# A change to a kernel

A Trainium2 kernel in Tile. Each change is traced through the code before it is run; then its result is given, and at the end why.

## The inputs

From the reference program:

~~~python
D_MODEL = 1024
BATCH = 1
SEQ = 2048
DEPTH = 1
GRID_W = 64
MEM_TOKENS = 256
MLSTM_HEADS = 4
MLSTM_QK_DIM = 64
MLSTM_V_DIM = 128
MLSTM_CHUNK = 64
MLSTM_CONV = 5
NA_HEADS = 8
NA_HEAD_DIM = 32
NA_WIN_ROWS = 8
NA_WIN_COLS = 16
MEM_HEADS = 4
MEM_HEAD_DIM = 64
N_BRANCH = 3
D_FF = 4 * D_MODEL
EPS = 1e-6
MLSTM_QK_W = MLSTM_HEADS * MLSTM_QK_DIM
MLSTM_V_W = MLSTM_HEADS * MLSTM_V_DIM
NA_W = NA_HEADS * NA_HEAD_DIM
MEM_W = MEM_HEADS * MEM_HEAD_DIM
IN_SPLITS = (2 * MLSTM_QK_W, MLSTM_V_W, MLSTM_V_W, 2 * MLSTM_HEADS, 2 * MLSTM_HEADS,
             3 * NA_W, MEM_W, N_BRANCH * D_MODEL)
D_IN = sum(IN_SPLITS)
kernel_name = 'hybrid_mlstm_natten_memxattn_block'
_drawn_inputs = setup_inputs
def setup_inputs(seed: int = 0) -> dict:
    key = jax.random.key(seed)
    ks = jax.random.split(key, 24)
    nrm = lambda k, shape, scale: jax.random.normal(k, shape, jnp.float32) * scale
    gain = lambda k, shape: 1.0 + 0.1 * jax.random.normal(k, shape, jnp.float32)
    L = DEPTH
    f_bias = (jnp.linspace(3.0, 6.0, MLSTM_HEADS, dtype=jnp.float32)[None, None, :]
              + nrm(ks[8], (L, 2, MLSTM_HEADS), 0.1))
    return {
        'x': nrm(ks[0], (BATCH, SEQ, D_MODEL), 1.0),
        'mem': nrm(ks[1], (BATCH, MEM_TOKENS, D_MODEL), 1.0),
        'g_mix': gain(ks[2], (L, D_MODEL)),
        'w_in': nrm(ks[3], (L, D_MODEL, D_IN), D_MODEL ** -0.5),
        'conv_w': nrm(ks[4], (L, MLSTM_CONV, 2 * MLSTM_QK_W), MLSTM_CONV ** -0.5),
        'conv_b': nrm(ks[5], (L, 2 * MLSTM_QK_W), 0.02),
        'b_igate': nrm(ks[6], (L, 2, MLSTM_HEADS), 0.1),
        'b_fgate': f_bias,
        'g_mlstm': gain(ks[7], (L, MLSTM_V_W)),
        'w_proj_mlstm': nrm(ks[9], (L, MLSTM_V_W, D_MODEL), MLSTM_V_W ** -0.5),
        'g_na_q': gain(ks[10], (L, NA_HEAD_DIM)),
        'g_na_k': gain(ks[11], (L, NA_HEAD_DIM)),
        'rpb': nrm(ks[12], (L, NA_HEADS, 2 * NA_WIN_ROWS - 1, 2 * NA_WIN_COLS - 1), 0.1),
        'w_proj_na': nrm(ks[13], (L, NA_W, D_MODEL), NA_W ** -0.5),
        'g_mem': gain(ks[14], (L, D_MODEL)),
        'w_mem_kv': nrm(ks[15], (L, D_MODEL, 2 * MEM_W), D_MODEL ** -0.5),
        'g_mem_q': gain(ks[16], (L, MEM_HEAD_DIM)),
        'g_mem_k': gain(ks[17], (L, MEM_HEAD_DIM)),
        'w_proj_mem': nrm(ks[18], (L, MEM_W, D_MODEL), MEM_W ** -0.5),
        'w_out': nrm(ks[19], (L, D_MODEL, D_MODEL), D_MODEL ** -0.5),
        'g_ffn': gain(ks[20], (L, D_MODEL)),
        'w_up': nrm(ks[21], (L, D_MODEL, D_FF), D_MODEL ** -0.5),
        'w_down': nrm(ks[22], (L, D_FF, D_MODEL), D_FF ** -0.5),
    }
def setup_inputs(seed=0):
    import zlib
    import numpy as np
    out = dict(_drawn_inputs(seed))
    spreads = {}
    factors = {'conv_b': 32.004,
     'b_igate': 64.0,
     'g_na_q': 6.629,
     'g_na_k': 6.582,
     'rpb': 28.737,
     'g_mem': 6.754,
     'g_mem_q': 8.0,
     'g_mem_k': 8.0,
     'g_mlstm': 7.255}
    for name, (base, spread) in spreads.items():
        noise = np.random.default_rng([zlib.crc32(name.encode()), seed]).standard_normal(out[name].shape)
        drawn = base * np.exp(spread * noise) if base else spread * noise
        out[name] = __import__('jax').numpy.asarray(drawn.astype(out[name].dtype))
    for name, factor in factors.items():
        out[name] = (out[name] * factor).astype(out[name].dtype)
    return out
~~~

## The kernel

This version passes the check below. Parts that the changes do not touch are left out, as marked.

~~~python
import numpy as np
import concourse.bass as bass
from concourse import mybir
F32 = mybir.dt.float32
F32R = mybir.dt.float32r
BF16 = mybir.dt.bfloat16
AF = mybir.ActivationFunctionType
ALU = mybir.AluOpType
AX = mybir.AxisListType
PSUM = bass.MemoryType.PSUM
DRAM = bass.MemoryType.DRAM
D = 1024
S = 2048
TB = 512
LOW = 200
LATER = 60
TICKS_2, START_2 = 4, 20
EV = {1: 2, 2: 2, 3: 9}
XT = 2
POOL_W = 4
LATER_3 = 6
STORE = 'sync'
ORDER_0 = (2, 3, 0, 1)
WSP, WRAW, AHEAD = 5, 3, 5
NB = S // TB
EPS = 1e-6
NEG = -1e30
FF = 4096
ROWS, GW = 32, 64
GATES_1 = [2, 3]
GATES_2 = [1, 0]
SPILL = [0, 1]
NA_RATE = {0: 1, 1: 1, 2: 1, 3: 2}
def units(g):
    def navm(w):
        return [(np.concatenate([w[q:q + 256, 2064:2576], w[q:q + 256, 1536:1552]], axis=1)
                 .reshape(2, 128, 528).transpose(1, 0, 2), 2) for q in range(0, 1024, 256)]
    def ch(w):
        return [(w[:, c:c + 128].reshape(8, 128, 128).transpose(1, 0, 2), 8) for c in range(0, w.shape[1], 128)]
    def tok(w):
        return [(w[q:q + 256, c:c + 512].reshape(2, 128, 512).transpose(1, 0, 2), 2)
                for c in range(0, w.shape[1], 512) for q in range(0, w.shape[0], 256)]
# ... lines 43 to 51 left out
def unit_index():
    shapes = dict(w_in=(D, 5648), w_mem_kv=(D, 512), w_proj_mlstm=(512, D), w_proj_na=(256, D),
                  w_proj_mem=(256, D), w_out=(D, D), w_up=(D, FF), w_down=(FF, D))
    out, n = {}, 0
    for name, us in units({k: np.zeros(v, np.int8) for k, v in shapes.items()}).items():
        out[name] = [(n + i, nk) for i, (_, nk) in enumerate(us)]
        n += len(us)
    return out
class Body:
    def __init__(self, tc, a):
        self.tc, self.nc, self.a = tc, tc.nc, a
        self.n = self.nw = 0
        self.streams, self.qkq, self.memq, self.aux_end = [], [], [], False
        self.na_ready, self.na_end, self.na_rate, self.tk = [], False, 1, 0
        self.jobs = []
        self.wplan, self.wready = self.plan(), []
    def t(self, tag, shape, bufs, dt=F32):
        self.n += 1
        return self.p_a.tile(list(shape), dt, name=f"{tag}_{self.n}", tag=tag, bufs=bufs)
    def ev(self):
        return self.t("ev", [128, 512], self.ev_bufs)
    def store(self, dst, src):
        getattr(self.nc, STORE).dma_start(dst, src)
    def ps(self, tag, shape=(128, 512)):
        self.n += 1
        return self.p_ps.tile(list(shape), F32, name=f"{tag}_{self.n}", tag=tag, padded_shape=[128, 512] if len(shape) == 2 else None)
    def tick(self):
        f = self.jobs.pop(0) if self.jobs else None
        if f:
            f()
        for g in list(self.streams):
            try:
                next(g)
            except StopIteration:
                self.streams.remove(g)
        self.tk = (self.tk + 1) % 4
    def drain(self):
        while self.streams:
            self.tick()
    def unit_stream(self, q, lanes):
        live = [None] * len(lanes)
        while q or any(live) or not self.aux_end:
            for i, ticks in enumerate(lanes):
                if self.tk not in ticks:
                    continue
                while live[i] or q:
# ... lines 98 to 101 left out
                    except StopIteration:
                        live[i] = None
            yield
    def plan(self):
        u = unit_index()
        out = list(u["w_mem_kv"])
        for b in range(NB):
            for n in ("naqk", "qk", "navm", "v"):
                out += u[n]
            if b in GATES_1:
                out += u["gate"]
            out += u["o"]
        for g in GATES_2:
            out += u["gate"]
        return out + (2 * (u["proj"] + u["w_out"]) + u["mlp"]) * (NB // 2)
    def fetch(self):
# ... lines 118 to 120 left out
        raw = self.p_w.tile([128, 1056], F32, name=f"wr_{self.n}", tag="wraw", bufs=WRAW)
        w = self.p_w.tile([128, 2, 1056], F32R, name=f"ws_{self.n}", tag="wsp", bufs=WSP)
# ... lines 123 to 125 left out
        nc.sync.dma_start(raw, self.a["w_units"][i] if i < first else self.a["w_navm"][i - first])
        prio = self.tc.cur_priority
        self.tc.cur_priority = prio + LATER
        nc.scalar.activation(w[:, 0], raw, AF.Copy)
        self.nw += 1
        eng = nc.gpsimd if self.nw % POOL_W == 0 else nc.vector
        eng.tensor_tensor(w[:, 1], raw, w[:, 0].bitcast(F32), ALU.subtract)
        self.tc.cur_priority -= LATER
        self.wready.append(w.rearrange("p l (k c) -> p l k c", k=nk))
    def take(self, n=4):
        while len(self.wready) < n + AHEAD and self.wplan:
            self.fetch()
        w, self.wready = self.wready[:n], self.wready[n:]
        return w
    def mm3(self, out, lhs, rhs, first, last):
        mm = self.nc.tensor.matmul
        mm(out, lhs[0], rhs[0], start=first, stop=False)
        mm(out, lhs[0], rhs[1], start=False, stop=False)
        mm(out, lhs[1], rhs[0], start=False, stop=last)
    def run(self):
        tc = self.tc
        with tc.tile_pool(name="c", bufs=1) as self.p_c, \
             tc.tile_pool(name="dr", bufs=1, space=DRAM) as self.p_d, \
             tc.tile_pool(name="w", bufs=1) as self.p_w:
            with tc.manual_schedule(engines={mybir.EngineType.PE}):
                self.phases()
    def psum(self, fn, **bufs):
        with self.tc.tile_pool(name="ps" + fn.__name__, bufs=1, space=PSUM) as pool:
            self.p_ps = PsPool(pool, bufs)
            fn()
    def phases(self):
# ... lines 157 to 159 left out
        with tc.tile_pool(name="h", bufs=1) as self.p_h:
            with tc.tile_pool(name="x", bufs=1) as self.p_x, \
                 tc.tile_pool(name="p1", bufs=1) as self.p_a:
                self.ev_bufs = EV[1]
                self.psum(self.phase_1, mm=2, tr=3, mx=3)
            with tc.tile_pool(name="p2", bufs=1) as self.p_a:
                self.ev_bufs = EV[2]
                self.psum(self.phase_2, mm=2, pn=2, mx=4)
            with tc.tile_pool(name="p3", bufs=1) as self.p_a:
                self.ev_bufs = EV[3]
                self.psum(self.phase_3, mm=5, tr=3)
        self.debug()
    def debug(self):
        for k, ap in self.a.items():
            if k.startswith("dbg_"):
                src = self.scr[k[4:]]
                if isinstance(src, list):
                    for i, s in enumerate(src):
                        self.nc.sync.dma_start(ap[i], s)
                else:
                    self.nc.sync.dma_start(ap, src)
    def consts(self):
        nc, a = self.nc, self.a
        ct = lambda name, shape, dt=F32: self.p_c.tile(shape, dt, name=name)
        self.ident = ct("ident", [128, 128])
        nc.vector.memset(self.ident, 0.0)
        nc.gpsimd.affine_select(out=self.ident, in_=self.ident, compare_op=ALU.not_equal, fill=1.0,
                                base=0, pattern=[[-1, 128]], channel_multiplier=1)
        self.mhalf = ct("mhalf", [128, 16])
        nc.vector.memset(self.mhalf, -0.5)
        self.gbc = ct("gbc", [128, D])
    def scratch(self):
        d = lambda name, shape, dt=F32: self.p_d.tile(shape, dt, name=name)
        self.scr = dict(
            qk=d("s_qk", [128, 4, S]),
            v=[d(f"s_v{b}", [TB, 512]) for b in range(NB)],
            og=[d(f"s_o{b}", [TB, 512]) for b in range(NB)],
            gate=[d(f"s_g{b}", [24, 128, TB]) for b in range(NB)],
            qs=d("s_qs", [128, 8, 2, 2, 2, 128]),
            ks=d("s_ks", [128, 2, 2, S]),
            vna=d("s_vna", [2, ROWS, 40, 256]),
            hf=[d(f"s_hf{c}", [128, 512]) for c in range(S // 128)],
            hna=d("s_hna", [128, 2, 2, S]),
            hmem=d("s_hmem", [128, 2, 2, S]),
            ig=d("s_ig", [8, S]),
            fg=d("s_fg", [8, S]),
            lf=d("s_lf", [8, S]),
            w=[[d(f"s_w{i}{b}", [4, TB]) for b in range(NB)] for i in range(2)],
            hm=[d(f"s_hm{b}", [128, 2, 4, TB]) for b in range(NB)],
            hT={b: d(f"s_hT{b}", [128, 2, 8, TB]) for b in SPILL},
        )
    def rstd(self, ss, n, tag):
        nc = self.nc
        k = ss.shape[1]
        self.n += 1
        r = self.p_c.tile([128, k], F32, name=f"rs_{self.n}", tag="rs" + tag, bufs=4)
        nc.gpsimd.tensor_scalar(r, ss, 1.0 / n, EPS, ALU.mult, ALU.add)
        nc.gpsimd.tensor_tensor(r, r, self.mhalf[:, :k], ALU.pow)
        return r
    def small(self, k, tag):
        self.n += 1
        return self.p_c.tile([128, k], F32, name=f"sm_{self.n}", tag=f"sm{tag}{k}", bufs=12)
    def prep(self, xt, gbc, out, junk):
        nc = self.nc
        ss = self.small(1, "x")
        nc.scalar.activation(junk, xt, AF.Square, accum_out=ss)
        r = self.rstd(ss, D, "x")
        nc.vector.scalar_tensor_tensor(out, xt, r, gbc, ALU.mult, ALU.mult)
    def trans_part(self, xh, dst, t, g):
        nc = self.nc
        p = self.ps("tr", (128, 4, 128))
        for j in range(4):
            nc.tensor.transpose(p[:, j], xh[:, j * 128:(j + 1) * 128], self.ident)
        hi = dst[:, 0, 4 * g:4 * g + 4, t * 128:(t + 1) * 128]
        lo = dst[:, 1, 4 * g:4 * g + 4, t * 128:(t + 1) * 128]
        nc.scalar.activation(hi, p, AF.Copy)
        nc.vector.tensor_tensor(lo, p, hi.bitcast(F32), ALU.subtract)
    def trans(self, xh, dst, t, later=0):
        jobs = [lambda g=g: self.trans_part(xh[:, g * 512:g * 512 + 512], dst, t, g) for g in range(2)]
        if later:
            self.jobs += [None] * (later - len(self.jobs) - 1) + jobs
        else:
            for f in jobs:
                f()
    def load_norm(self, src, gbc, gsrc=None):
        self.n += 1
        xt = self.p_x.tile([128, D], F32, name=f"xt_{self.n}", tag="xt", bufs=XT)
        self.nc.sync.dma_start(xt, src)
        if gsrc:
            self.nc.sync.dma_start(gbc, gsrc)
        junk = self.p_x.tile([128, D], BF16, name=f"xq_{self.n}", tag="xq", bufs=1)
        self.prep(xt, gbc, xt, junk)
        return xt
    def phase_1(self):
        nc, a = self.nc, self.a
        p_a = self.p_a
        self.xorder = [(0, t) for t in ORDER_0] + [(b, t) for b in range(1, NB) for t in range(4)]
        self.xhs = []
        self.hT = self.p_h.tile([128, 2, 8, TB], F32R, name="hT", tag="hT", bufs=1)
        self.streams = [self.unit_stream(self.qkq, [(1,)]), self.unit_stream(self.memq, [(0, 2)]), self.na_stream()]
        self.mem_setup()
        self.bif = p_a.tile([16, 1], F32, name="bif")
        nc.sync.dma_start(self.bif, a["b_if"])
        cw = p_a.tile([128, 4, 6], F32, name="cw")
        nc.sync.dma_start(cw, a["conv_wb"])
        self.cw = p_a.tile([128, 4, 6], F32, name="cws")
        nc.vector.tensor_scalar(self.cw[:, 0:2], cw[:, 0:2], 1.0 / 16, None, ALU.mult)
        nc.vector.tensor_scalar(self.cw[:, 2:4], cw[:, 2:4], 0.5, None, ALU.mult)
        self.halo = p_a.tile([128, 4, 4], F32, name="halo")
        nc.vector.memset(self.halo, 0.0)
        gna = p_a.tile([128, 2], F32, name="gna_raw")
        nc.sync.dma_start(gna, a["g_na"])
        self.gna = p_a.tile([128, 2], F32, name="gna")
        nc.vector.tensor_scalar(self.gna[:, 0:1], gna[:, 0:1], 32 ** -0.5, None, ALU.mult)
        nc.vector.tensor_copy(self.gna[:, 1:2], gna[:, 1:2])
        for b in range(NB):
            self.na_rate = NA_RATE[b]
            self.block_a(b)
        self.aux_end = self.na_end = True
        self.drain()
    def prep_x(self):
        if self.xorder:
            b, t = self.xorder.pop(0)
            r0 = b * TB + t * 128
            self.xhs.append((self.load_norm(self.a["x"][r0:r0 + 128], self.gbc), t))
    def trans_x(self, later=1):
        if self.xhs:
            xh, t = self.xhs.pop(0)
            self.trans(xh, self.hT, t, later)
    def lhs_tok(self, hT, k, t):
        sl = slice(t * 128, (t + 1) * 128)
        return hT[:, 0, k, sl], hT[:, 1, k, sl]
    def tok_group(self, lhsT, w, t, cols=slice(0, 512), every=2):
        p = self.ps("mm")[:, :cols.stop - cols.start]
        for k in range(8):
            wk = w[k // 2]
            self.mm3(p, self.lhs_tok(lhsT, k, t), (wk[:, 0, k % 2, cols], wk[:, 1, k % 2, cols]), k == 0, k == 7)
            if k % every == every - 1:
                self.tick()
        return p
    def ch_group(self, w, rhs, ks=range(8)):
        p = self.ps("mm")
        for k in ks:
            self.mm3(p, (w[:, 0, k], w[:, 1, k]), (rhs[:, 0, k], rhs[:, 1, k]), k == ks[0], k == ks[-1])
            if k % 2:
                self.tick()
        return p
    def block_a(self, b):
        nc, a = self.nc, self.a
        hT = self.hT
        w = self.take(4)
        for i, t in enumerate(ORDER_0 if b == 0 else range(4)):
            if i == 0 or b == 0 and i < 3:
                self.trans_x()
                self.prep_x()
            p = self.tok_group(hT, w, t)
            z = self.t("zna", [128, 512], 3)
            nc.scalar.activation(z, p, AF.Copy)
            self.qkq.append(self.na_qk(b, t, z.rearrange("p (a b) -> p a b", b=32)))
        if b in SPILL:
            self.store(self.scr["hT"][b], hT.bitcast(F32))
        for c in range(4):
            self.conv(b, c, self.ch_group(self.take(1)[0], hT))
        w = self.take(4)
        zif = self.t("zif", [128, 4, 16], 1)
        for t in range(4):
            p = self.tok_group(hT, w, t, slice(0, 256), 4)
            s = self.ev()[:, 0:256]
            nc.scalar.activation(s, p, AF.Copy)
            for half in range(2):
                for r in range(2):
                    p0 = r * 64 + half * 24
                    self.store(self.scr["vna"][half, 8 * b + 2 * t + r], s[p0:p0 + 40])
            p = self.tok_group(hT, w, t, slice(256, 528), 4)
            z = self.t("zm", [128, 256], 4)
            nc.vector.tensor_copy(z, p[:, 0:256])
            nc.scalar.activation(zif[:, t], p[:, 256:272], AF.Copy)
            self.memq.append(self.mem_unit(b, t, z))
        for g in {0: [0], 1: [1, 2], 2: [3, 4], 3: [5, 6, 7]}[b]:
            self.na_ready.append(g)
        self.jobs += [None, None, lambda: self.if_rows(b, zif)]
        w = self.take(4)
        for t in range(4):
            p = self.tok_group(hT, w, t)
            s = self.ev()
            nc.scalar.activation(s, p, AF.Copy)
            self.store(self.scr["v"][b][t * 128:(t + 1) * 128], s)
        if b in GATES_1:
            for j in range(24):
                self.gate(b, j)
        w = self.take(4)
        for t in range(4):
            if t:
                self.trans_x()
            self.prep_x()
            p = self.tok_group(hT, w, t)
            s = self.ev()
            nc.scalar.activation(s, p, AF.Tanh, scale=0.5)
            self.store(self.scr["og"][b][t * 128:(t + 1) * 128], s)
            if b == NB - 1:
                ts = slice(t * 128, (t + 1) * 128)
                nc.sync.dma_start(hT[:, :, :, ts].bitcast(F32), self.scr["hT"][GATES_2[0]][:, :, :, ts])
    def if_rows(self, b, zif):
        nc = self.nc
        p = self.ps("tr", (128, 4, 128))
        for t in range(4):
            nc.tensor.transpose(p[0:16, t], zif[:, t], self.ident)
        s = self.ev()
        nc.scalar.activation(s[0:16], p[0:16].rearrange("p a b -> p (a b)"), AF.Identity, bias=self.bif)
        for j, name in enumerate(("ig", "fg")):
            self.store(self.scr[name][:, b * TB:(b + 1) * TB], s[8 * j:8 * j + 8])
    def gate(self, b, j):
        p = self.ch_group(self.take(1)[0], self.hT)
        s = self.ev()
        self.nc.scalar.activation(s, p, AF.Tanh, scale=0.5)
        self.store(self.scr["gate"][b][j], s)
    def late_gates(self, more):
        while self.gq and more():
            b, j = self.gq.pop(0)
            if j == 0 and b != GATES_2[0]:
                for k in range(0, 8, 2):
                    self.nc.sync.dma_start(self.hT[:, :, k:k + 2].bitcast(F32), self.scr["hT"][b][:, :, k:k + 2])
                for _ in range(TICKS_2):
                    self.tick()
            self.gate(b, j)
    def phase_2(self):
        nc, a = self.nc, self.a
        self.ml_consts()
        self.ml_logsig()
        self.streams = [self.ml_stream()]
        self.gq = [(b, j) for b in GATES_2 for j in range(24)]
        self.late_gates(lambda: self.streams)
        self.drain()
    def ml_stream(self):
        for _ in range(START_2):
            yield
        dirs = [list(range(16)), list(range(15, -1, -1))]
        live = [[], []]
        when = {0: [(2, 0)], 1: [(1, 1), (2, 1), (0, 1)], 2: [(3, 0), (1, 2)], 3: [(1, 3)]}
        d = 0
        while any(dirs) or any(live[0]) or any(live[1]):
            c = dirs[d].pop(0) if dirs[d] else None
            if c is not None and c % 4 == (0, 3)[d]:
                self.ml_block(d, c // 4)
            live[d] = [None if c is None else self.ml_chunk(d, c)] + live[d][:3]
            for tick in range(4):
                for age, _ in when[tick]:
                    if age < len(live[d]) and live[d][age]:
                        next(live[d][age], None)
                yield
            if len(live[d]) == 4:
                live[d][3] = None
            d = 1 - d
    def conv(self, b, c, p):
        nc = self.nc
        last = b == NB - 1
        n = TB + 2 if last else TB
        self.n += 1
        z = self.p_a.tile([128, TB + 6], F32, name=f"cz_{self.n}", tag="cz", bufs=2)
        nc.vector.tensor_copy(z[:, 0:4], self.halo[:, c])
        nc.scalar.activation(z[:, 4:4 + TB], p, AF.Copy)
        if last:
            nc.vector.memset(z[:, 4 + TB:], 0.0)
        else:
            nc.vector.tensor_copy(self.halo[:, c], z[:, TB:TB + 4])
        prio = self.tc.cur_priority
        self.tc.cur_priority = prio + LOW
        y = self.p_a.tile([128, TB + 2], F32, name=f"cy_{self.n}", tag="cy", bufs=2)[:, :n]
        nc.vector.tensor_scalar(y, z[:, 0:n], self.cw[:, c, 0:1], self.cw[:, c, 5:6], ALU.mult, ALU.add)
        for k in range(1, 5):
            nc.vector.scalar_tensor_tensor(y, z[:, k:k + n], self.cw[:, c, k:k + 1], y, ALU.mult, ALU.add)
        th = self.p_a.tile([128, TB + 2], F32, name=f"ct_{self.n}", tag="cy", bufs=2)[:, :n]
        nc.scalar.activation(th, y, AF.Tanh, scale=8.0 if c < 2 else 1.0)
        nc.vector.scalar_tensor_tensor(y, th, 1.0, y, ALU.add, ALU.mult)
        j0 = 2 if b == 0 else 0
        t0 = b * TB - 2
        self.store(self.scr["qk"][:, c, t0 + j0:t0 + n], y[:, j0:n])
        self.tc.cur_priority -= LOW
    def ml_consts(self):
        nc, p = self.nc, self.p_a
        t = lambda name, shape, dt=F32: p.tile(shape, dt, name=name)
# ... lines 441 to 468 left out
    def row(self, tag, shape, bufs=2):
        self.n += 1
        return self.p_a.tile(list(shape), F32, name=f"{tag}_{self.n}", tag=tag, bufs=bufs)
    def quarters(self):
        x = self.ev()
        return [x[:, i * 128:i * 128 + 128] for i in range(4)]
    def ml_logsig(self):
        nc = self.nc
        view = lambda ap: ap.rearrange("r (s t) -> (r s) t", t=128)
        f, e, u, l = self.quarters()
        nc.sync.dma_start(f, view(self.scr["fg"]))
# ... lines 480 to 487 left out
        nc.vector.scalar_tensor_tensor(l, f, 0.0, l, ALU.min, ALU.subtract)
        self.store(view(self.scr["lf"]), l)
    def ml_block(self, d, b):
        nc = self.nc
# ... lines 492 to 495 left out
        P = {x: y[hs] for x, y in self.packs[n].items()}
        ig, lf, bs, m, w = (P[x] for x in "ifbmw")
        nc.sync.dma_start(ig, self.scr["ig"][4 * d:4 * d + 4, b * TB:(b + 1) * TB])
        nc.sync.dma_start(lf, self.scr["lf"][4 * d:4 * d + 4, b * TB:(b + 1) * TB])
        rev = (lambda x: x[:, ::-1]) if d else (lambda x: x)
        nc.vector.tensor_tensor_scan(rev(bs), self.reset[hs], rev(lf), 0.0, ALU.mult, ALU.add)
        cm, ce = (m[:, 1:], m[:, 0:1]) if d == 0 else (m[:, :TB], m[:, TB:])
# ... lines 503 to 519 left out
        nc.scalar.activation(w, w, AF.Exp)
        self.store(self.scr["w"][d][b], w)
        p = self.ps("mx", (128, 4, 128))
        for c in range(4):
# ... lines 524 to 527 left out
    def ml_chunk(self, d, c):
# ... lines 529 to 534 left out
        R = self.rows[d, b]
# ... lines 536 to 545 left out
        nc.gpsimd.tensor_tensor(rd[64:100], self.bd, R["rp"][:, cs].unsqueeze(1).to_broadcast([36, 4, 128]), ALU.mult)
        yield
        pd = self.ps("mx", (128, 4, 128))
        nc.tensor.matmul(pd, R["at"][:, cs], rd, start=True, stop=True)
        de = self.t(f"de{d}", [128, 4, 128], 1)
        nc.scalar.activation(de, pd, AF.Exp)
        nc.gpsimd.affine_select(out=de, in_=de, compare_op=ALU.is_ge, fill=0.0, base=0,
                                pattern=[[0, 4], [1, 128] if d == 0 else [-1, 128]],
                                channel_multiplier=-1 if d == 0 else 1)
        yield
        pt = self.t(f"pt{d}", [128, 4, 128], 2)
        par = lambda x, i: x.rearrange("p (a b) t -> p a b t", b=2)[:, :, i]
        psc = [self.ps("mx", (128, 2, 128)) for _ in range(2)]
        for j in range(2):
# ... lines 560 to 562 left out
        for i in range(2):
            nc.vector.tensor_tensor(par(pt, i), psc[i], par(de, i), ALU.mult)
        yield
        pkw = self.ps("mx")
        pk = pkw[:, 0:256].rearrange("p (a b) -> p a b", b=64)
# ... lines 568 to 576 left out
        if second:
            og = self.t(f"og{d}", [128, 512], 1)
            nc.sync.dma_start(og, self.scr["og"][b][cs])
            nc.vector.scalar_tensor_tensor(og, og, 1.0, self.gml, ALU.add, ALU.mult)
        yield
        if second:
            hf = self.t(f"hf{d}", [128, 4, 128], 1)
            nc.sync.dma_start(hf, self.scr["hf"][c].rearrange("t (h e) -> t h e", h=4))
        C = self.state[d]
        pn = [self.ps("pn", (128, 2, 129)) for _ in range(2)]
        for j in range(2):
            for h in (2 * j, 2 * j + 1):
                nc.tensor.matmul(pn[h % 2][:, j], pt[:, h], v1[:, h], start=True, stop=first)
            for h in (2 * j, 2 * j + 1) if not first else ():
                hp = slice((h % 2) * 64, (h % 2) * 64 + 64)
                nc.tensor.matmul(pn[h % 2][:, j], qw[hp, j], C[hp, j], start=False, stop=True)
        yield
        if not final:
            pu = self.ps("mx", (128, 2, 129))
            for h in range(4):
                hp = slice((h % 2) * 64, (h % 2) * 64 + 64)
                nc.tensor.matmul(pu[hp, h // 2], kw[:, h], v1[:, h], start=True, stop=True)
            Cn = self.row("C%d" % d, (128, 2, 129))
            for j in range(2):
                if first:
                    nc.vector.tensor_copy(Cn[:, j], pu[:, j])
                else:
                    nc.vector.scalar_tensor_tensor(Cn[:, j], C[:, j], wb[:, j, tl:tl + 1],
                                                   pu[:, j], ALU.mult, ALU.add)
            self.state[d] = Cn
        den = self.small(4, "l")
        for j in range(2):
            nc.scalar.activation(den[:, j::2], pn[j][:, :, 128], AF.Abs)
        nc.vector.tensor_tensor(den, den, R["em"][:, cc], ALU.max)
        rec = self.small(4, "l")
        nc.vector.reciprocal(rec, den)
        h = self.t(f"h{d}", [128, 4, 128], 2)
        for j in range(2):
            nc.vector.tensor_tensor(par(h, j), pn[j][:, :, 0:128],
                                    rec[:, j::2].unsqueeze(2).to_broadcast([128, 2, 128]), ALU.mult)
        if not second:
            self.store(self.scr["hf"][c], h.rearrange("p a b -> p (a b)"))
            return
        nc.vector.tensor_tensor(h, h, hf, ALU.add)
        ss = self.small(4, "l")
        for i in range(4):
            nc.scalar.activation(hf[:, i], h[:, i], AF.Square, accum_out=ss[:, i:i + 1])
        rs = self.rstd(ss, 128, "l")
        nc.vector.tensor_tensor(h, h, rs.unsqueeze(2).to_broadcast([128, 4, 128]), ALU.mult)
        h2 = h.rearrange("p a b -> p (a b)")
        nc.vector.tensor_tensor(h2, h2, og, ALU.mult)
        yield
        p = self.ps("tr", (128, 4, 128))
        for j in range(4):
            nc.tensor.transpose(p[:, j], h[:, j], self.ident)
        hm = self.t("hm", [128, 2, 4, 128], 1, F32R)
        nc.scalar.activation(hm[:, 0], p, AF.Copy)
        nc.vector.tensor_tensor(hm[:, 1], p, hm[:, 0].bitcast(F32), ALU.subtract)
        for l in range(2):
            self.store(self.scr["hm"][b][:, l, :, cs], hm[:, l].bitcast(F32))
        yield
    def na_qk(self, b, t, z):
        nc = self.nc
        sq = self.t("sq", [128, 16, 32], 1)
        nc.gpsimd.tensor_tensor(sq, z, z, ALU.mult)
        ss = self.small(16, "q")
        nc.vector.tensor_reduce(ss, sq, AX.X, ALU.add)
        r = self.rstd(ss, 32, "q")
        yield
        nc.vector.tensor_tensor(z, z, r.unsqueeze(2).to_broadcast([128, 16, 32]), ALU.mult)
        yield
        pt = self.ps("tr", (128, 4, 128))
        zf = z.rearrange("p a b -> p (a b)")
        for i in range(4):
            nc.tensor.transpose(pt[:, i], zf[:, i * 128:(i + 1) * 128], self.ident)
        if t % 2 == 0:
            self.stq = self.t("stq", [128, 2, 2, 2, 128], 1, F32R)
        rows = slice(t % 2 * 64, t % 2 * 64 + 64)
        g = self.gna[:, 0:1]
        for hg in range(2):
            pv = pt[:, hg].rearrange("p (r f c) -> p f r c", r=2, f=2)
            hi, lo = (self.stq[:, hg, l, :, rows].rearrange("p f (r c) -> p f r c", r=2) for l in range(2))
            nc.scalar.activation(hi, pv, AF.Copy, scale=g)
            for f in range(2):
                nc.vector.scalar_tensor_tensor(lo[:, f], pv[:, f], g, hi[:, f].bitcast(F32), ALU.mult, ALU.subtract)
        if t % 2 == 1:
            fl = lambda x: x.rearrange("p a b c d -> p (a b c d)")
            self.store(fl(self.scr["qs"][:, 2 * b + t // 2]), fl(self.stq).bitcast(F32))
        stk = self.t("stk", [128, 2, 2, 128], 1, F32R)
        g = self.gna[:, 1:2]
        nc.scalar.activation(stk[:, :, 0], pt[:, 2:4], AF.Copy, scale=g)
        nc.vector.scalar_tensor_tensor(stk[:, :, 1], pt[:, 2:4], g, stk[:, :, 0].bitcast(F32), ALU.mult, ALU.subtract)
        t0 = b * TB + t * 128
        self.store(self.scr["ks"][:, :, :, t0:t0 + 128].rearrange("p a b t -> p (a b) t"),
                   stk.rearrange("p a b t -> p (a b) t").bitcast(F32))
    def na_stream(self):
        todo, fetched, prev, ready = [], [], [None, None], []
        cur = last = None
        while True:
            while self.na_ready:
                g = self.na_ready.pop(0)
                todo += [(g, hg, half) for hg in range(2) for half in range(2)]
            if todo and not fetched and (cur is None or cur["h"] > 0):
                last = self.na_unit(*todo.pop(0), last)
                fetched.append(last)
            if cur is None and not fetched and self.na_end and not any(prev) and not ready:
                return
            lane = self.tk // 2
            if self.tk % 2 == 0:
                if prev[lane]:
                    self.na_transpose(*prev[lane])
                    if prev[lane][1] == 3:
                        ready.append(prev[lane][0])
                    prev[lane] = None
            else:
                for x in ready[:1] if lane == 0 else []:
                    ready.remove(x)
                    self.na_values(x)
                if lane == 1 or self.na_rate == 2:
                    if cur is None and fetched and fetched[0]["wait"] <= 0:
                        cur = fetched.pop(0)
                    if cur:
                        prev[lane] = self.na_scores(cur, cur["h"])
                        cur["h"] += 1
                        if cur["h"] == 4:
                            cur = None
            for u in fetched:
                u["wait"] -= 1
            yield
    def na_load_qk(self, g, hg, kr0, nr):
        nc = self.nc
        q = self.p_a.tile([96, 4, 256], F32R, name=f"naq{g}_{hg}", tag="naq", bufs=2)
        k = self.p_a.tile([96, 4, 11 * 64], F32R, name=f"nak{g}_{hg}", tag="nak", bufs=2)
        qs = self.scr["qs"][:, g, hg].rearrange("(h d) l f t -> d h l (f t)", d=32)
        ks = self.scr["ks"][:, hg, :, kr0 * 64:(kr0 + nr) * 64].rearrange("(h d) l t -> d h l t", d=32)
        for i, (lq, lk) in enumerate(((0, 0), (0, 1), (1, 0))):
            ds = slice(32 * i, 32 * i + 32)
            nc.sync.dma_start(q[ds].bitcast(F32), qs[:, :, lq])
            nc.sync.dma_start(k[ds, :, :nr * 64].bitcast(F32), ks[:, :, lk])
        return q, k
    def na_unit(self, g, hg, half, before):
# ... lines 718 to 725 left out
        for h in range(4):
            bias = self.p_a.tile([128, 440], F32, name=f"nab{g}_{hg}_{half}_{h}", tag="nab", bufs=4)
# ... lines 728 to 730 left out
        vt = self.p_a.tile([120, 4, 128], F32, name=f"nav{g}_{hg}_{half}", tag="nav", bufs=2)
        src = self.scr["vna"][half, kr0:kr0 + nr, :, hg * 128:(hg + 1) * 128].rearrange("r k c -> (r k) c")
        nf = nr // 3
        nc.sync.dma_start(vt[:, :nf], src[:nf * 120].rearrange("(j p) c -> p j c", p=120))
        nc.sync.dma_start(vt[:nr % 3 * 40, nf], src[nf * 120:])
        u["vt"] = vt
        return u
# ... lines 738 to 756 left out
    def na_transpose(self, u, h, sb):
        nc = self.nc
        nkt = len(u["kts"])
        ptp = self.ps("tr", (128, 4, 128))
        for j in range(nkt):
            nc.tensor.transpose(ptp[0:120, j], sb[:, j * 120:(j + 1) * 120], self.ident)
        pt = self.t("npt", [120, 4, 128], 4)
        if h % 2 == 0:
            nc.scalar.activation(pt[:, :nkt], ptp[0:120, :nkt], AF.Copy)
        else:
            nc.vector.tensor_copy(pt[:, :nkt], ptp[0:120, :nkt])
        u["pts"].append(pt)
    def na_values(self, u):
        nc = self.nc
        g, hg, half, ho, kts, pts = (u[x] for x in ("g", "hg", "half", "ho", "kts", "pts"))
        po = self.ps("mx")[:, 0:128]
        for j, (r0, n) in enumerate(kts):
            for h in range(4):
                nc.tensor.matmul(po[h * 32:(h + 1) * 32], u["vt"][:n * 40, j, h * 32:(h + 1) * 32], pts[h][:n * 40, j],
                                 start=j == 0, stop=j == len(kts) - 1, tile_position=(0, h * 32))
        hv = ho.rearrange("p l (r c) -> p l r c", c=64)[:, :, :, half * 32:half * 32 + 32]
        pv = po.rearrange("p (r c) -> p r c", c=32)
        nc.scalar.activation(hv[:, 0], pv, AF.Copy)
        nc.vector.tensor_tensor(hv[:, 1], pv, hv[:, 0].bitcast(F32), ALU.subtract)
        if half == 1:
            self.store(self.scr["hna"][:, :, hg, g * 256:(g + 1) * 256], ho.bitcast(F32))
    def mem_setup(self):
        nc, a, p_a = self.nc, self.a, self.p_a
        gbc = p_a.tile([128, 4 * 704], F32, name="gmem", tag="nak", bufs=2)[:, :D]
        for t in range(2):
            self.trans(self.load_norm(a["mem"][t * 128:(t + 1) * 128], gbc, t == 0 and a["g_mem"]), self.hT, t)
        w = self.take(4)
        nc.sync.dma_start(self.gbc, a["g_mix"])
        self.prep_x()
        gq = p_a.tile([128, 2], F32, name="gmqk_raw")
        nc.sync.dma_start(gq, a["g_mem_qk"])
        self.gmqk = p_a.tile([128, 2], F32, name="gmqk")
        nc.vector.tensor_scalar(self.gmqk[:, 0:1], gq[:, 0:1], 0.125, None, ALU.mult)
        nc.vector.tensor_copy(self.gmqk[:, 1:2], gq[:, 1:2])
        self.mk = p_a.tile([128, 2, 2, 256], F32R, name="mk")
        self.mv = p_a.tile([128, 2, 256], F32, name="mv")
        for t in range(2):
            if t:
                self.trans_x()
            p = self.tok_group(self.hT, w, t)
            z = self.t("zm", [128, 256], 4)
            nc.scalar.activation(z, p[:, 0:256], AF.Copy)
            nc.vector.tensor_copy(self.mv[:, t], p[:, 256:512])
            self.memq.append(self.mem_keys(t, z))
            self.prep_x()
    def mem_keys(self, t, z):
        yield from self.mem_norm(z)
        yield
        self.mem_trans(z, self.mk[:, :, :, t * 128:(t + 1) * 128], self.gmqk[:, 1:2])
    def mem_norm(self, z):
        nc = self.nc
        z4 = z.rearrange("p (h e) -> p h e", h=4)
        sq = self.t("sq", [128, 16, 32], 1).rearrange("p (h x) e -> p h (x e)", h=4)[:, :, 0:64]
        nc.gpsimd.tensor_tensor(sq, z4, z4, ALU.mult)
        ss = self.small(4, "m")
        nc.vector.tensor_reduce(ss, sq, AX.X, ALU.add)
        r = self.rstd(ss, 64, "m")
        yield
        nc.vector.tensor_tensor(z4, z4, r.unsqueeze(2).to_broadcast([128, 4, 64]), ALU.mult)
    def mem_trans(self, z, dst, g):
        nc = self.nc
        pt = self.ps("tr", (128, 4, 128))[:, 0:2]
        for p in range(2):
            nc.tensor.transpose(pt[:, p], z[:, p * 128:(p + 1) * 128], self.ident)
        nc.scalar.activation(dst[:, 0], pt, AF.Copy, scale=g)
        nc.vector.scalar_tensor_tensor(dst[:, 1], pt, g, dst[:, 0].bitcast(F32), ALU.mult, ALU.subtract)
    def mem_unit(self, b, t, z):
        nc = self.nc
        yield from self.mem_norm(z)
        yield
        q = self.t("mq", [128, 2, 2, 128], 1, F32R)
        self.mem_trans(z, q, self.gmqk[:, 0:1])
        yield
        yield
        es = []
        psc = [self.ps("mx", (128, 2, 256)) for _ in range(2)]
        for p in range(2):
            for i, (lq, lk) in enumerate(((0, 0), (0, 1), (1, 0))):
                for j in range(2):
                    js = slice(j * 64, j * 64 + 64)
                    nc.tensor.matmul(psc[j][:, p], q[js, lq, p], self.mk[js, lk, p], start=i == 0, stop=i == 2)
        for j in range(2):
            nm = self.small(2, "m")
            nc.vector.tensor_reduce(nm, psc[j], AX.X, ALU.max, negate=True)
            sm = self.small(2, "m")
            e = self.t("me", [128, 2, 256], 2)
            for p in range(2):
                nc.scalar.activation(e[:, p], psc[j][:, p], AF.Exp, bias=nm[:, p:p + 1], accum_out=sm[:, p:p + 1])
            rs = self.small(2, "m")
            nc.vector.reciprocal(rs, sm)
            nc.vector.tensor_tensor(e, e, rs.unsqueeze(2).to_broadcast([128, 2, 256]), ALU.mult)
            es.append(e)
        yield
        yield
        ptp = []
        for e in es:
            tp = self.ps("tr", (128, 4, 128))
            for p in range(2):
                for kt in range(2):
                    nc.tensor.transpose(tp[:, 2 * p + kt], e[:, p, kt * 128:(kt + 1) * 128], self.ident)
            pT = self.t("mpT", [128, 4, 128], 2)
            nc.scalar.activation(pT, tp, AF.Copy)
            ptp.append(pT)
            yield
        po = self.ps("mx", (128, 4, 128))
        for p in range(2):
            for kt in range(2):
                for j in range(2):
                    h = 2 * p + j
                    nc.tensor.matmul(po[j * 64:(j + 1) * 64, p], self.mv[:, kt, h * 64:(h + 1) * 64], ptp[j][:, 2 * p + kt],
                                     start=kt == 0, stop=kt == 1, tile_position=(0, j * 64))
        ho = self.t("mho", [128, 2, 2, 128], 1, F32R)
        nc.scalar.activation(ho[:, 0], po[:, 0:2], AF.Copy)
        nc.vector.tensor_tensor(ho[:, 1], po[:, 0:2], ho[:, 0].bitcast(F32), ALU.subtract)
        t0 = b * TB + t * 128
        self.store(self.scr["hmem"][:, :, :, t0:t0 + 128], ho.bitcast(F32))
    def phase_3(self):
        nc, a = self.nc, self.a
        A, C = (self.t(n, [128, 2, 8, TB], 1, F32R) for n in "AC")
        B = self.hT
        order = list(reversed(range(NB)))
        self.load_mix(order[0], A)
        nc.sync.dma_start(self.gbc, a["g_ffn"])
        self.late_gates(lambda: True)
        for i, b in enumerate(order):
            self.merge(b, A, B)
# ... lines 888 to 891 left out
            if i % 2:
                self.mlp(order[i - 1:i + 1], accs, (C, A), B, lambda: i + 1 < NB and self.load_mix(order[i + 1], A))
    def load_mix(self, b, mix):
        ts = slice(b * TB, (b + 1) * TB)
        for k in range(0, 8, 2):
            for l in range(2):
                if k < 4:
                    src = self.scr["hm"][b][:, l, k:k + 2]
                else:
                    src = self.scr["hna" if k < 6 else "hmem"][:, l, :, ts]
                self.nc.sync.dma_start(mix[:, l, k:k + 2].bitcast(F32), src)
    def merge(self, b, mix, yT):
        nc = self.nc
# ... lines 905 to 918 left out
    def out_proj(self, b, yT, xT):
        nc, a = self.nc, self.a
        acc = []
        for half in range(2):
            w = self.take(4)
            for t in range(4):
# ... lines 925 to 932 left out
                if half == 1:
                    ss = self.small(1, "x")
                    nc.scalar.activation(self.t("ev", [128, D], EV[3], BF16), acc[t], AF.Square, accum_out=ss)
                    r = self.rstd(ss, D, "x")
                    self.jobs += [None] * (LATER_3 - len(self.jobs) - 1)
                    for g in range(2):
                        xh, cs = self.ev(), slice(g * 512, g * 512 + 512)
                        nc.vector.scalar_tensor_tensor(xh, acc[t][:, cs], r, self.gbc[:, cs], ALU.mult, ALU.mult)
                        self.jobs.append(lambda xh=xh, t=t, g=g: self.trans_part(xh, xT, t, g))
        return acc
    def mlp(self, bs, accs, xTs, aT, then):
        nc, a = self.nc, self.a
        for c in range(FF // 512):
# ... lines 946 to 958 left out
            for half in range(2):
                w = self.take(2)
                for i in range(2):
                    for t in range(4):
                        p = self.ps("mm")
                        ts = slice(t * 128, (t + 1) * 128)
                        for k in range(4):
                            wk = w[k // 2]
                            self.mm3(p, (aT[:, 0, 4 * i + k, ts], aT[:, 1, 4 * i + k, ts]), (wk[:, 0, k % 2], wk[:, 1, k % 2]),
                                     k == 0, k == 3)
                        x = accs[i][t][:, half * 512:half * 512 + 512]
                        nc.vector.tensor_tensor(x, x, p, ALU.add)
                        if c == FF // 512 - 1:
                            r0 = bs[i] * TB + t * 128
                            self.store(a["out"][r0:r0 + 128, half * 512:half * 512 + 512], x)
class PsPool:
    def __init__(self, pool, bufs):
        self.pool, self.bufs = pool, bufs
    def tile(self, shape, dt, name, tag, padded_shape=None):
        n = int(np.prod(shape[1:]))
        if tag not in self.bufs:
            tag = "mx"
        t = self.pool.tile([128, 512], dt, name=name, tag=tag, bufs=self.bufs[tag])
        t = t[:, :n]
        if len(shape) == 3:
            t = t.rearrange("p (a b) -> p a b", b=shape[2])
        return t
# ... lines 986 to 1002 left out
def layout(inp):
    g = {k: (v[0] if k not in ("x", "mem") else v[0]) for k, v in inp.items()}
    bc = lambda v: np.ascontiguousarray(np.broadcast_to(v.reshape(1, -1), (128, v.size)))
    w = g["w_in"]
    bif = np.concatenate([g["b_igate"].reshape(8, 1), g["b_fgate"].reshape(8, 1)])
# ... lines 1008 to 1011 left out
    return dict(
# ... lines 1013 to 1015 left out
        g_na=np.stack([np.tile(g["g_na_q"], 4), np.tile(g["g_na_k"], 4)], axis=1),
        g_mem_qk=np.stack([np.tile(g["g_mem_q"], 2), np.tile(g["g_mem_k"], 2)], axis=1),
        rpb=_rpb_layout(g["rpb"]))
def kernel(**inputs):
# ... lines 1020 to 1024 left out
    for k, v in layout({k: np.asarray(v) for k, v in inputs.items()}).items():
        v = np.ascontiguousarray(v)
        arrays[f"in_{k}_dram"] = v
        a[k] = nc.dram_tensor(f"in_{k}_dram", v.shape, mybir.dt.from_np(v.dtype), kind="ExternalInput").ap()
    a["out"] = nc.dram_tensor("out_0_dram", (S, D), F32, kind="ExternalOutput").ap()
# ... lines 1030 to 1034 left out
~~~

## The check

Each version is built for the chip and then run in the instruction-level simulator with its race detector on. The run must end, and the outputs must be finite and agree with the reference within bounds. A version can fail by a data race, a semaphore race, a deadlock, NaN or inf, wrong values, a read of memory that it has not written, or a refusal by the build. The simulator fills memory that was never written with NaN and refuses most reads of bytes that still belong to an earlier tile. Tile gives a tile its slot at its first write; tiles of one tag take their slots in the order in which the code first writes them, while other ready work may be reordered; a deadlock over slots is found when the kernel is built.

## Change 1, to the kernel above

~~~diff
--- before.py
+++ after.py
@@ -224,7 +224,9 @@
         ss = self.small(1, "x")
         nc.scalar.activation(junk, xt, AF.Square, accum_out=ss)
         r = self.rstd(ss, D, "x")
+        self.tc.cur_priority += 0
         nc.vector.scalar_tensor_tensor(out, xt, r, gbc, ALU.mult, ALU.mult)
+        self.tc.cur_priority -= 0
     def trans_part(self, xh, dst, t, g):
         nc = self.nc
         p = self.ps("tr", (128, 4, 128))
@@ -317,7 +319,8 @@
             nc.scalar.activation(z, p, AF.Copy)
             self.qkq.append(self.na_qk(b, t, z.rearrange("p (a b) -> p a b", b=32)))
         if b in SPILL:
-            self.store(self.scr["hT"][b], hT.bitcast(F32))
+            for k in range(8):
+                self.jobs += [lambda k=k: self.store(self.scr["hT"][b][:, :, k], hT[:, :, k].bitcast(F32)), None]
         for c in range(4):
             self.conv(b, c, self.ch_group(self.take(1)[0], hT))
         w = self.take(4)
@@ -358,7 +361,13 @@
             self.store(self.scr["og"][b][t * 128:(t + 1) * 128], s)
             if b == NB - 1:
                 ts = slice(t * 128, (t + 1) * 128)
-                nc.sync.dma_start(hT[:, :, :, ts].bitcast(F32), self.scr["hT"][GATES_2[0]][:, :, :, ts])
+                src = self.scr["hT"][GATES_2[0]]
+                if t < 3:
+                    nc.sync.dma_start(hT[:, :, :, ts].bitcast(F32), src[:, :, :, ts])
+                else:
+                    for k in range(0, 8, 2):
+                        for l in range(2):
+                            nc.sync.dma_start(hT[:, l, k:k + 2, ts].bitcast(F32), src[:, l, k:k + 2, ts])
     def if_rows(self, b, zif):
         nc = self.nc
         p = self.ps("tr", (128, 4, 128))
@@ -643,7 +652,9 @@
         nc.vector.tensor_reduce(ss, sq, AX.X, ALU.add)
         r = self.rstd(ss, 32, "q")
         yield
+        self.tc.cur_priority += 100
         nc.vector.tensor_tensor(z, z, r.unsqueeze(2).to_broadcast([128, 16, 32]), ALU.mult)
+        self.tc.cur_priority -= 100
         yield
         pt = self.ps("tr", (128, 4, 128))
         zf = z.rearrange("p a b -> p (a b)")
@@ -817,7 +828,9 @@
         nc.vector.tensor_reduce(ss, sq, AX.X, ALU.add)
         r = self.rstd(ss, 64, "m")
         yield
+        self.tc.cur_priority += 100
         nc.vector.tensor_tensor(z4, z4, r.unsqueeze(2).to_broadcast([128, 4, 64]), ALU.mult)
+        self.tc.cur_priority -= 100
     def mem_trans(self, z, dst, g):
         nc = self.nc
         pt = self.ps("tr", (128, 4, 128))[:, 0:2]
~~~

### Trace

1. The hunks, in diff order.
 - `prep`: `cur_priority += 0` and `-= 0` around the `scalar_tensor_tensor` that writes `out` (tag `xt`).
 - `block_a`, spill: for b in `SPILL` = [0, 1], one store of all of `hT` becomes 16 entries on `self.jobs`, eight stores of `hT[:, :, k]` to `scr["hT"][b][:, :, k]`, each followed by `None`.
 - `block_a`, reload at b = 3: for t = 0, 1, 2 the same DMA; for t = 3 eight DMAs over (l, k pair), tokens 384 to 511.
 - `na_qk`: the in-place scaling of `z` (tag `zna`, 3 slots) is traced with priority +100.
 - `mem_norm`: the same for `z4` (tag `zm`, 4 slots).

2. The `prep` hunk adds and subtracts zero. No instruction, tile or order changes, so nothing follows from it.

3. Shapes of the spill. `hT` is [128, 2, 8, 512] in F32R, and `d(f"s_hT{b}", [128, 2, 8, TB])` is F32. Both `[:, :, k]` views are [128, 2, 512]; `.bitcast(F32)` keeps four-byte elements, so the DMA does not cast. Partitions stay in dim 0. k = 0 to 7 covers every element that the old store covered.

4. What do the lambdas capture? `k=k` binds the column at creation. `b` and `hT` come from the frame of `block_a`; `b` is a parameter and no later line there assigns it, and `hT` is assigned once. `self.scr` stays the same dictionary. Each lambda therefore names its intended slice whenever it runs.

5. When do the lambdas run, and could hT already hold the next block? `tick` pops one entry. At b = 0, `mem_setup` at t = 1 queues one pair of transposes by `trans_x`, and its `tok_group` ticks four times (k = 1, 3, 5, 7). In the first loop of `block_a`, i = 0, 1, 2 each queue two entries (`[None] * (1 - 0 - 1)` is empty), and each group pops four. i = 3 queues nothing. The list is empty when the 16 entries are added.

6. Next come four `ch_group` calls, each with `if k % 2: self.tick()`, hence four ticks. Trip c = 0 pops store 0, None, store 1, None. Trip c = 1 pops stores 2 and 3, c = 2 pops 4 and 5, c = 3 pops 6, None, 7, None. The list is empty again before `w = self.take(4)` for the navm units. Sixteen entries meet exactly sixteen ticks.

7. The next writers of `hT` are the `trans_part` jobs queued by `trans_x()` in the output-gate loop, at t = 1, 2, 3. They are traced after the navm and v groups. All eight stores are therefore traced as readers of the old data, and Tile puts the write-after-read wait on the later writes. Even a backlog would keep the order, as `self.jobs += ... + jobs` appends behind the stores and `pop(0)` is first in, first out.

8. b = 1: the fourth tile of x is queued by `trans_x` at i = 0, in two entries popped in the first group. The remaining twelve ticks of that loop find nothing, so the stores start from an empty list again, after all writes of block 1's `hT`. Could the three entries of `if_rows` from block 0 linger? They are appended after the navm groups and the v groups tick 16 times, so they are gone. The transposes of the output loop are two per group against four ticks. Blocks 2 and 3 add no spill entries.

9. Does the deferred store upset another job's timing? `if_rows` is queued after the convs, when the list is empty by step 6, so its position is as before. The streams run in the same `tick` after the job; their printed code adds nothing to `self.jobs`, though lines 98 to 101 of `unit_stream` are left out.

10. The sync queue: each store waits for writes to `hT` traced before it, namely those of `trans_part` on ScalarE and VectorE for the current block. Those writes need PSUM tag `tr` and earlier PE work, none of which needs the spill to finish. Weight fetches on the same queue may sit behind a store, but the store depends on work earlier on PE than the groups those weights feed. No cycle closes.

11. Reload at b = 3. `GATES_2[0]` is 1, so `src` is the spill of block 1. Its eight columns were all written by step 8, and the load of each token slice reads all of them. The Trainium skill states that DMAs through one engine are not ordered, so each load needs waits on the stores' completion; both go through one DRAM tile, whose accesses Tile tracks, as that language layer generates all semaphores. The spill of block 0 is read later by `late_gates`, and it also has all eight columns.

12. For t = 3 the pieces are `hT[:, l, k:k + 2, ts]` and `src[:, l, k:k + 2, ts]`, both [128, 2, 128]. k = 0, 2, 4, 6 and l = 0, 1 tile the [128, 2, 8, 128] slice exactly once: 8 × 2 × 128 = 2048 elements per partition, equal to 2 × 8 × 128. The name `src` hides no other use in `block_a`.

13. Is anything still reading tokens 384 to 511 when they are overwritten? The 24 `gate(3, j)` groups and `tok_group(hT, w, 3)` are traced earlier in block 3, so the loads wait for those matmuls. At b = 3 `xorder` is exhausted and `trans_x` finds no `xhs` beyond block 3's own, so no later transpose writes over the loaded columns. The first `gate(1, 0)` in phase 2 reads the whole slice and depends on all eight loads.

14. Priority in `na_qk`. The pair `+= 100` and `-= 100` encloses one instruction with no `yield` between, so other streams never see the raised value. In `mem_norm` the `yield` also precedes the pair. The offset is relative, so it returns to its former level.

15. Can the later rank of the scaling make a slot cycle? `z` was first written by the ScalarE or VectorE copy out of PSUM, so the scaling claims no slot. It releases `r` (tags `rsq`, `rsm`, 4 slots) and enables the transposes on PE, whose order is manual. If a later tile of `zna` or of the `rs` tags lacks a slot, its writer is not ready, while the scaling is ready as soon as `r` exists and gets VectorE in turn. `conv` defers by 200 the slot-claiming writes of `cy`, a stronger form of the same delay; here only an in-place write moves. Data order is kept: square, reduce, `rstd`, scaling and transpose are chained through `sq`, `ss`, `r` and `z`.

16. Hazards of the moved instruction: both inputs are SBUF tensors from partition 0, so they start in one quadrant, and a wait on `r` from GpSimd stands before it. No operand is altered.

17. Weighing: the riskiest access is the deferred spill reading `hT` while the next block is prepared. It is closed by the 16 ticks of the four `ch_group` calls and by the first-in-first-out `self.jobs`. The split reload covers its slice once, and the priority changes move only an in-place write. Some doubt remains over how the builder's scheduler ranks deferred work. The forecast is that the version passes.

Verdict before the run: it passes the check (chance of passing: 90 in 100).

### Result

The version passed the check.

## Why change 1 passed

A near version produced NaN or inf:

~~~text
NonfiniteError: s_qs_86 has 32768 nan elements, 100%
~~~

From that version to this one:

~~~diff
--- before.py
+++ after.py
@@ -225,5 +225,7 @@
         nc.scalar.activation(junk, xt, AF.Square, accum_out=ss)
         r = self.rstd(ss, D, "x")
+        self.tc.cur_priority += 0
         nc.vector.scalar_tensor_tensor(out, xt, r, gbc, ALU.mult, ALU.mult)
+        self.tc.cur_priority -= 0
     def trans_part(self, xh, dst, t, g):
         nc = self.nc
@@ -651,6 +653,7 @@
         r = self.rstd(ss, 32, "q")
         yield
-        yield
+        self.tc.cur_priority += 100
         nc.vector.tensor_tensor(z, z, r.unsqueeze(2).to_broadcast([128, 16, 32]), ALU.mult)
+        self.tc.cur_priority -= 100
         yield
         pt = self.ps("tr", (128, 4, 128))
@@ -826,5 +829,7 @@
         r = self.rstd(ss, 64, "m")
         yield
+        self.tc.cur_priority += 100
         nc.vector.tensor_tensor(z4, z4, r.unsqueeze(2).to_broadcast([128, 4, 64]), ALU.mult)
+        self.tc.cur_priority -= 100
     def mem_trans(self, z, dst, g):
         nc = self.nc
~~~

Rule, from the code: `na_load_qk` gets a dependency only on stores to `scr["qs"]` traced before it, so the `na_qk` unit must finish first.

Block 0 visits tiles in `ORDER_0 = (2, 3, 0, 1)`. Group 0's queries are tiles 0 and 1, so the fourth unit makes the store `self.scr["qs"][:, 2 * b + t // 2]` for group 0. Lane `(1,)` advances `qkq` once in four ticks. After the first unit is appended there are 3 + 4 + 4 = 11 advances (remaining q/k token groups, convs, navm groups) before `self.na_ready.append(g)`. With two yields, assuming the partly left-out loop starts the next unit when one ends, the units finish at advances 3, 5, 7 and 9, inside the 11.

The near version has a second bare `yield` before the scaling. Its units end at 4, 7, 10 and 13, so the first `na_stream` load is traced before the store. The message fits: one load `qs[:, :, lq]` is 32 × 4 × 256 = 32768 elements, 100% NaN, in `s_qs`. This version delays the scaling by `cur_priority += 100` instead, which leaves the trace order, and so the dependency, alone.

The spill keeps its order through sixteen job entries and sixteen conv ticks.

On a chip. No chip run of this version is shown, and a pass in the simulator leaves that open.

The trace in hindsight. The forecast was right. Steps 5 to 8 decide the spill and steps 11 to 13 the reload; their counts recompute. Step 14 saw that the priority pair crosses no yield, but the trace never counted `qkq` advances against `na_ready`, so the place where the near version broke was left unexamined. Step 9 rested on the left-out lines of `unit_stream`, and step 15 partly on the builder's ranking of deferred work. The pass settles the doubt in step 17 for this build: the priority offsets neither deadlock nor reorder data.

To carry over. When work in a generator-driven kernel is delayed, check whether it moves in trace order or only in scheduling priority: an added `yield` can place a DRAM store after the load that needs it, so count advances up to the first reader, using the real tile order.
